# A change to a kernel

A Trainium2 kernel in Tile. Each change is traced through the code before it is run; then its result is given, and at the end why.

## The inputs

From the reference program:

~~~python
D_MODEL = 1024
BATCH = 1
SEQ = 2048
DEPTH = 1
DEC_BATCH = 8
DEC_SEQ = 8
PAST_LEN = 16384
PAGE_SIZE = 128
D_MIX = 2 * D_MODEL
W_POOL = D_MIX // 2
W_LRU = D_MIX - W_POOL
POOL_WINDOWS = (2, 4, 8, 16)
N_POOL_GROUPS = 4
POOL_GROUP = W_POOL // N_POOL_GROUPS
POOL_BUF = 15
LRU_HEADS = 8
LRU_HEAD_DIM = W_LRU // LRU_HEADS
CONV_WIDTH = 4
CONV_BUF = CONV_WIDTH - 1
LRU_C = 8.0
NORM_EPS = 1e-6
D_IN = 2 * W_POOL + 2 * W_LRU
kernel_name = "hymba_pool_rglru_decoder_step"
_drawn_inputs = setup_inputs
def setup_inputs(seed: int = 0) -> dict:
    key = jax.random.key(seed)
    ks = jax.random.split(key, 20)
    f32 = jnp.float32
    a0 = jax.random.uniform(ks[15], (DEPTH, W_LRU), f32, 0.9, 0.999)
    a_base = a0 ** (1.0 / LRU_C)
    return {
        "x_prompt": jax.random.normal(ks[0], (BATCH, SEQ, D_MODEL), f32),
        "x_sample": jax.random.normal(ks[1], (DEC_BATCH, DEC_SEQ, D_MODEL), f32),
        "state_pool": jax.random.normal(ks[2], (DEPTH, DEC_BATCH, POOL_BUF, W_POOL), f32),
        "state_conv": jax.random.normal(ks[3], (DEPTH, DEC_BATCH, CONV_BUF, W_LRU), f32),
        "state_lru": 0.5 * jax.random.normal(ks[4], (DEPTH, DEC_BATCH, W_LRU), f32),
        "norm_pre": 1.0 + 0.1 * jax.random.normal(ks[5], (DEPTH, D_MODEL), f32),
        "norm_post": 1.0 + 0.1 * jax.random.normal(ks[6], (DEPTH, D_MODEL), f32),
        "w_in": jax.random.normal(ks[7], (DEPTH, D_MODEL, D_IN), f32) * D_MODEL ** -0.5,
        "pool_w": jax.random.normal(ks[8], (DEPTH, N_POOL_GROUPS, POOL_GROUP, POOL_GROUP), f32) * POOL_GROUP ** -0.5,
        "pool_scale": 1.0 + 0.1 * jax.random.normal(ks[9], (DEPTH, W_POOL), f32),
        "conv_w": jax.random.normal(ks[10], (DEPTH, CONV_WIDTH, W_LRU), f32) * CONV_WIDTH ** -0.5,
        "conv_b": 0.02 * jax.random.normal(ks[11], (DEPTH, W_LRU), f32),
        "lru_wa": jax.random.normal(ks[12], (DEPTH, LRU_HEADS, LRU_HEAD_DIM, LRU_HEAD_DIM), f32) * LRU_HEAD_DIM ** -0.5,
        "lru_ba": 0.02 * jax.random.normal(ks[13], (DEPTH, W_LRU), f32),
        "lru_wx": jax.random.normal(ks[14], (DEPTH, LRU_HEADS, LRU_HEAD_DIM, LRU_HEAD_DIM), f32) * LRU_HEAD_DIM ** -0.5,
        "lru_bx": 0.02 * jax.random.normal(ks[16], (DEPTH, W_LRU), f32),
        "lru_lam": jnp.log(a_base) - jnp.log1p(-a_base),
        "w_out": jax.random.normal(ks[17], (DEPTH, D_MIX, D_MODEL), f32) * D_MIX ** -0.5,
    }
def setup_inputs(seed=0):
    import zlib
    import numpy as np
    out = dict(_drawn_inputs(seed))
    spreads = {}
    factors = {'lru_ba': 8.0, 'lru_bx': 7.673}
    for name, (base, spread) in spreads.items():
        noise = np.random.default_rng([zlib.crc32(name.encode()), seed]).standard_normal(out[name].shape)
        drawn = base * np.exp(spread * noise) if base else spread * noise
        out[name] = __import__('jax').numpy.asarray(drawn.astype(out[name].dtype))
    for name, factor in factors.items():
        out[name] = (out[name] * factor).astype(out[name].dtype)
    return out
~~~

## The kernel

This version passes the check below. Parts that the changes do not touch are left out, as marked.

~~~python
import math
from contextlib import ExitStack
import numpy as np
import concourse.bass as bass
import concourse.tile as tile
from concourse import mybir
from concourse._compat import with_exitstack
F32 = mybir.dt.float32
F32R = mybir.dt.float32r
I32 = mybir.dt.int32
AF = mybir.ActivationFunctionType
ALU = mybir.AluOpType
P = 128
D = 1024
KT = D // P
T_P = 2048
N_S, S_S = 8, 8
T_ALL = T_P + N_S * S_S
CW = 426
CHUNKS = [(s, min(s + CW, T_ALL)) for s in range(0, T_ALL, CW)]
NCH = len(CHUNKS)
LAST = NCH - 1
XO = 16
XR = [(s - (XO if e == T_ALL else 0), e) for s, e in CHUNKS]
assert all(b - a <= CW for a, b in XR)
PW = T_P - CHUNKS[LAST][0]
PB = 15
CB = 3
SP_ST = PB + S_S
SC_ST = CB + S_S
W_LRU_LAST = PW + N_S * SC_ST
TW = max(PB + CW, W_LRU_LAST, 512)
EW = max(PB + CW, PB + PW + N_S * SP_ST, 512)
NG = 4
WINDOWS = (2, 4, 8, 16)
NH = 8
NBLK = 16
EPS = 1e-6
LOG2E = 1.4426950408889634
LN2_HI = 0.693359375
LN2_LO = -2.12194440e-4
ROUND = 12582912.0
PIECE = 512
C_SCALE, C_CW, C_CB, C_BA, C_BX, C_LAM, C_NP = 0, 8, 40, 48, 56, 64, 72
N_PAR = 80
WIN_LATE = (3,)
T3, T1, T2, T4 = range(4)
# ... lines 48 to 56 stand in the diff
    tc: tile.TileContext,
    xt: bass.AP,
    x: bass.AP,
    w_in: bass.AP,
    w_pt: bass.AP,
    pool_w: bass.AP,
    lru_w: bass.AP,
    w_out: bass.AP,
    par: bass.AP,
    norm_post: bass.AP,
    st_pool: bass.AP,
    st_conv: bass.AP,
    st_lru: bass.AP,
    y: bass.AP,
    o_pool: bass.AP,
    o_conv: bass.AP,
    o_lru: bass.AP,
):
    nc = tc.nc
    sb = ctx.enter_context(tc.tile_pool(name="sb", bufs=1))
    ps = ctx.enter_context(tc.tile_pool(name="ps", bufs=4, space=bass.MemoryType.PSUM))
    def t_tile(name, dtype=F32):
        return sb.tile([P, TW], dtype, tag="t", bufs=T_BUFS, name=name)
    def e_tile(name):
        return sb.tile([P, EW], F32, tag="e", bufs=E_BUFS, name=name)
    def raw_tile(name):
        return sb.tile([P, 512], F32, tag="raw", bufs=RAW_BUFS, name=name)
    def half_tile(name, dtype=F32R):
        return sb.tile([P, 2, 4 * P], dtype, tag="whl", bufs=8, name=name)
    def z_psum(name):
        return ps.tile([P, 512], F32, tag="z", bufs=4, name=name)
    def s_psum(name):
        return ps.tile([P, 512], F32, tag="s", bufs=4, name=name)
    def split(hi, lo, src, hi_eng, lo_eng):
        if hi_eng is nc.scalar:
            hi_eng.copy(out=hi, in_=src)
        else:
            hi_eng.tensor_copy(out=hi, in_=src)
        lo_eng.tensor_tensor(out=lo, in0=src, in1=hi.bitcast(F32), op=ALU.subtract)
    nc.scalar.preload_act_table_set("natural_log_exp_and_others")
    parT = sb.tile([P, N_PAR], F32, name="parT")
    def col(base, i):
        return parT[:, base + i:base + i + 1]
    ones = sb.tile([P, P], F32, name="ones")
    nc.vector.memset(ones, 1.0)
    epsT = sb.tile([P, 2], F32, name="epsT")
# ... lines 103 to 108 stand in the diff
    lam4 = sb.tile([P, NH], F32, name="lam4")
    def softplus4():
        lam = parT[:, C_LAM:C_LAM + NH]
        V = nc.vector
        s8 = sb.tile([P, 6, NH], F32, name="s8")
        n8 = sb.tile([P, NH], I32, name="n8")
        z, n, r, q, e, m = (s8[:, i, :] for i in range(6))
        V.tensor_scalar(out=m, in0=lam, scalar1=-1.0, scalar2=0.0, op0=ALU.mult, op1=ALU.max)
        V.scalar_tensor_tensor(out=z, in0=lam, scalar=-1.0, in1=lam, op0=ALU.mult, op1=ALU.max)
        V.tensor_scalar(out=n, in0=z, scalar1=LOG2E, scalar2=126.0, op0=ALU.mult, op1=ALU.min)
        V.tensor_scalar(out=n, in0=n, scalar1=ROUND, scalar2=-ROUND, op0=ALU.add, op1=ALU.add)
        V.scalar_tensor_tensor(out=r, in0=n, scalar=LN2_HI, in1=z, op0=ALU.mult, op1=ALU.subtract)
        V.scalar_tensor_tensor(out=r, in0=n, scalar=LN2_LO, in1=r, op0=ALU.mult, op1=ALU.add)
        V.tensor_scalar(out=r, in0=r, scalar1=-1.0, scalar2=None, op0=ALU.max)
        V.tensor_scalar(out=q, in0=r, scalar1=1.0 / math.factorial(8), scalar2=None, op0=ALU.mult)
        for i in range(7, 0, -1):
            V.scalar_tensor_tensor(out=q, in0=q, scalar=1.0 / math.factorial(i), in1=r, op0=ALU.add, op1=ALU.mult)
        V.tensor_scalar(out=n, in0=n, scalar1=-1.0, scalar2=127.0, op0=ALU.mult, op1=ALU.add)
        V.tensor_copy(out=n8, in_=n)
        V.tensor_scalar(out=n8, in0=n8, scalar1=23, scalar2=None, op0=ALU.logical_shift_left)
        V.scalar_tensor_tensor(out=e, in0=q, scalar=1.0, in1=n8.bitcast(F32), op0=ALU.add, op1=ALU.mult)
        V.tensor_scalar(out=q, in0=e, scalar1=2.0, scalar2=None, op0=ALU.add)
        V.reciprocal(out=q, in_=q)
        V.tensor_tensor(out=e, in0=e, in1=q, op=ALU.mult)
        V.tensor_tensor(out=r, in0=e, in1=e, op=ALU.mult)
        V.tensor_scalar(out=q, in0=r, scalar1=1.0 / 15, scalar2=None, op0=ALU.mult)
        for i in range(6, 0, -1):
            V.scalar_tensor_tensor(out=q, in0=q, scalar=1.0 / (2 * i + 1), in1=r, op0=ALU.add, op1=ALU.mult)
        V.scalar_tensor_tensor(out=q, in0=q, scalar=1.0, in1=e, op0=ALU.add, op1=ALU.mult)
        V.scalar_tensor_tensor(out=q, in0=q, scalar=2.0, in1=m, op0=ALU.mult, op1=ALU.add)
        V.tensor_scalar(out=lam4, in0=q, scalar1=4.0, scalar2=None, op0=ALU.mult)
    mixed = tc.dram_tile([P, NBLK, T_ALL], F32, name="mixed")
    def load_w(blk):
        t = []
        for h in range(2):
            r = raw_tile(f"wr{blk}_{h}")
            nc.sync.dma_start(out=r, in_=w_in[blk, :, 512 * h:512 * (h + 1)])
            t.append(half_tile(f"w{blk}_{h}"))
            split(t[h][:, 0, :], t[h][:, 1, :], r, nc.scalar, nc.gpsimd)
        return t
    def load_small(src, n, name):
        r = raw_tile(name + "r")
        nc.sync.dma_start(out=r[:, :n], in_=src)
        return split_small(r, n, name)
    def split_small(r, n, name):
        t = sb.tile([P, 2, 512], F32R, tag="sw", bufs=1, name=name)
        split(t[:, 0, :n], t[:, 1, :n], r[:, :n], nc.scalar, nc.gpsimd)
        return t
    wtd = tc.dram_tile([P, 4, KT, PIECE], F32, name="wtd")
    s2d = tc.dram_tile([P, N_PAIR, 2, PIECE], F32, name="s2d")
    def tp_tile(name):
        return sb.tile([P, 512], F32, tag="tp", bufs=4, name=name)
    def half_slot(name, dtype):
        return sb.tile([P, KT * CW], dtype, tag="xn", bufs=2 * NCH, name=name)
    xn = [None] * NCH
    xraw = [None] * NCH
    def load_x(c, k0, k1):
        lo, hi = XR[c]
        W = hi - lo
        if xraw[c] is None:
            xraw[c] = half_slot(f"xr{c}", F32)
        dst = xraw[c][:, k0 * W:k1 * W].rearrange("p (k t) -> p k t", t=W)
        return nc.sync.dma_start(out=dst, in_=xt[:, k0:k1, lo:hi])
    def x_part(c, k):
        lo, hi = XR[c]
        W = hi - lo
        if xraw[c] is not None:
            return xraw[c][:, k * W:(k + 1) * W]
# ... lines 177 to 196 stand in the diff
            xn[c] = half_slot(f"xh{c}", F32R), half_slot(f"xl{c}", F32R)
        los = []
        def lo():
            if los:
                p, src = los.pop(0)
                lo_part(c, p, src, lo_engs[p.start // W * len(lo_engs) // KT])
        for k in range(KT):
            src = x_part(c, k)
            last = nc.vector.scalar_tensor_tensor(
                out=src, in0=src, scalar=col(C_NP, k), in1=r, op0=ALU.mult, op1=ALU.mult)
            n = 1 if xraw[c] is None or (c == 1 and k < 2) else 2
            if n == 1 or k % 2:
                k0 = k + 1 - n
                if n == 2:
                    src = xraw[c][:, k0 * W:(k + 1) * W]
# ... lines 212 to 218 stand in the diff
        return last
    def lo_part(c, p, src, eng):
        eng.tensor_tensor(out=xn[c][1][:, p], in0=src, in1=xn[c][0][:, p].bitcast(F32), op=ALU.subtract)
    def w_k(w, k):
        if len(w) == 2:
            return (w[k // 4][:, i, (k % 4) * P:(k % 4 + 1) * P] for i in range(2))
        o = k % 2 * 256 + w[4] * P
        return (w[k // 2][:, i, o:o + P] for i in range(2))
    def z_k(out, w, c, k, ext=False):
        W = XR[c][1] - XR[c][0]
        o = 0 if ext or c < LAST else XO
        wh, wl = w_k(w, k)
        xh, xl = (xn[c][i][:, k * W + o:(k + 1) * W] for i in range(2))
        nc.tensor.matmul(out, lhsT=wh, rhs=xh, start=(k == 0), stop=False)
        nc.tensor.matmul(out, lhsT=wh, rhs=xl, start=False, stop=False)
        nc.tensor.matmul(out, lhsT=wl, rhs=xh, start=False, stop=(k == KT - 1))
    def z_matmul(w, c, name, ext=False):
        lo, hi = XR[c] if ext else CHUNKS[c]
        out = z_psum(name)[:, :hi - lo]
        for k in range(KT):
            z_k(out, w, c, k, ext)
        return out
    def mm3(out, terms):
        n = len(terms)
        for i, (wh, wl, ah, al) in enumerate(terms):
            nc.tensor.matmul(out, lhsT=wh, rhs=ah, start=(i == 0), stop=False)
            nc.tensor.matmul(out, lhsT=wh, rhs=al, start=False, stop=False)
            nc.tensor.matmul(out, lhsT=wl, rhs=ah, start=False, stop=(i == n - 1))
    def seq8(ap, base, stride, off, n):
        return ap[:, base:base + N_S * stride].rearrange("p (s t) -> p s t", t=stride)[:, :, off:off + n]
    def hist_tile(name):
        return sb.tile([P, 16], F32, tag="hist", bufs=4, name=name)
    def pool_evac(blk, j, c, Z, hist, rs):
        E = e_tile(f"e{blk}_{c}")
        W = CHUNKS[c][1] - CHUNKS[c][0]
# ... lines 254 to 257 left out
        if rs is not None:
            nc.vector.tensor_tensor(out=E[:, PB:PB + W], in0=Z, in1=rs, op=ALU.mult)
        elif c < LAST:
            nc.scalar.copy(out=E[:, PB:PB + W], in_=Z)
        else:
            if hist is None:
                nc.scalar.copy(out=E[:, 0:PB + PW], in_=Z[:, XO - PB:XO + PW])
                Z = Z[:, XO:]
            else:
                nc.scalar.copy(out=E[:, PB:PB + PW], in_=Z[:, :PW])
            nc.scalar.copy(
# ... lines 269 to 271 left out
            sp = sb.tile([P, N_S, PB], F32, tag="sp", bufs=2, name=f"sp{blk}")
# ... lines 273 to 275 left out
        if c < (LAST if blk < 2 else LAST - 1):
            nh = hist_tile(f"hp{blk}_{c}")
            nc.gpsimd.tensor_copy(out=nh[:, :PB], in_=E[:, CW:CW + PB])
        return E, nh
    def pool_window(blk, g, c, E):
        w = WINDOWS[g]
        L = PB + CW if c < LAST else PB + PW + N_S * SP_ST
        src, sh = E, 1
        cur = None
        while sh < w:
            dst = (t_tile if g == 0 and c < LAST else e_tile)(f"s{blk}_{c}_{sh}")
            last = 2 * sh == w
            first = PB if last else 2 * sh - 1
            nc.vector.tensor_tensor(
                out=dst[:, first:L], in0=src[:, first:L], in1=src[:, first - sh:L - sh], op=ALU.add
# ... lines 291 to 293 left out
        d = t_tile(f"d{blk}_{c}")
        W = CHUNKS[c][1] - CHUNKS[c][0]
        if c < LAST:
            nc.vector.scalar_tensor_tensor(
                out=d[:, :W], in0=S[:, PB:PB + W], scalar=1.0 / w, in1=E[:, PB:PB + W],
                op0=ALU.mult, op1=ALU.subtract)
        else:
# ... lines 301 to 303 left out
            nc.vector.scalar_tensor_tensor(
                out=d[:, PW:W].rearrange("p (s t) -> p s t", t=S_S),
                in0=seq8(S, PB + PW, SP_ST, PB, S_S), scalar=1.0 / w,
                in1=seq8(E, PB + PW, SP_ST, PB, S_S), op0=ALU.mult, op1=ALU.subtract)
            op = sb.tile([P, N_S + 1, PB], F32, tag="op", bufs=1, name=f"op{blk}")
# ... lines 309 to 311 left out
        if c == 0:
            f = t_tile(f"df{blk}")
            nc.vector.tensor_tensor(out=f[:, :w - 1], in0=S[:, PB:PB + w - 1], in1=rcnt[:, :w - 1], op=ALU.mult)
            nc.vector.tensor_tensor(out=d[:, :w - 1], in0=f[:, :w - 1], in1=E[:, PB:PB + w - 1], op=ALU.subtract)
        if g and c < LAST:
            return d[:, :W]
        dh = t_tile(f"dh{blk}_{c}", F32R)
        dl = t_tile(f"dl{blk}_{c}", F32R)
        split(dh[:, :W], dl[:, :W], d[:, :W], nc.scalar, nc.gpsimd)
        return dh[:, :W], dl[:, :W]
    stores = []
    def pool_mm(g, c, ds, sgs, pw):
        Ys = []
        for j in range(2):
            Y = s_psum(f"y{2 * g + j}_{c}")[:, :CHUNKS[c][1] - CHUNKS[c][0]]
# ... lines 327 to 329 left out
            Ys.append(Y)
        return Ys
    def pool_out(g, c, sgs, Ys):
        lo, hi = CHUNKS[c]
        for j in range(2):
# ... lines 335 to 337 left out
            stores.append(nc.sync.dma_start(out=mixed[:, blk, lo:hi], in_=sgs[j]))
    def load_pw(g):
        return load_small(pool_w[g], 512, f"pw{g}")
    def fold_load(g, q):
        r = raw_tile(f"wt{g}_{q}")
        nc.sync.dma_start(out=r, in_=w_pt[g, q])
        h = sb.tile([P, EW], F32R, tag="e", bufs=E_BUFS, name=f"wth{g}_{q}")[:, :512]
        l = sb.tile([P, 512], F32R, tag="raw", bufs=RAW_BUFS, name=f"wtl{g}_{q}")
        split(h, l, r, nc.scalar, nc.gpsimd)
        return h, l
    def fold_mm(g, q, hr, pw):
        F = s_psum(f"f{g}_{q}")
# ... lines 350 to 358 left out
    def w_combos():
        for k in range(KT):
            r = {}
            for i, j in ((0, 0), (1, 1), (0, 1), (1, 0)):
                r[i, j] = tp_tile(f"wo{k}_{i}{j}")
# ... lines 364 to 381 left out
    def pool_direct(g, c, ds, sgs):
        lo, hi = CHUNKS[c]
        for j in range(2):
# ... lines 385 to 387 left out
            stores.append(nc.sync.dma_start(out=mixed[:, blk, lo:hi], in_=sgs[j]))
    def pool_tail(g, c, ds, sgs, pw):
        pool_out(g, c, sgs, pool_mm(g, c, ds, sgs, pw))
    def conv_stage(b, c, U, hist):
        W = CHUNKS[c][1] - CHUNKS[c][0]
        E = e_tile(f"u{b}_{c}")
        n = W if c < LAST else W_LRU_LAST
        if c < LAST:
            nc.scalar.copy(out=E[:, CB:CB + W], in_=U)
        else:
            nc.scalar.copy(out=E[:, CB:CB + PW], in_=U[:, :PW])
            nc.scalar.copy(
# ... lines 400 to 406 left out
        if c == LAST:
            nc.gpsimd.tensor_copy(out=seq8(E, CB + PW, SC_ST, 0, CB), in_=stc[:, b])
        xs = e_tile(f"xs{b}_{c}")[:, :n]
        nc.scalar.activation(
            out=xs, in_=U if c < LAST else E[:, CB:CB + n], func=AF.Identity,
            scale=col(C_CW + 8 * CB, b), bias=col(C_CB, b))
        for k in range(CB):
            nc.vector.scalar_tensor_tensor(
                out=xs, in0=E[:, k:k + n], scalar=col(C_CW + 8 * k, b), in1=xs, op0=ALU.mult, op1=ALU.add)
        nh = None
        if c < LAST:
            nh = hist_tile(f"hu{b}_{c}")
            nc.gpsimd.tensor_copy(out=nh[:, :CB], in_=E[:, CW:CW + CB])
# ... lines 420 to 424 left out
    def conv_split(b, c, xs):
        n = xs.shape[-1]
        xh = t_tile(f"xh{b}_{c}", F32R)[:, :n]
        xl = t_tile(f"xl{b}_{c}", F32R)[:, :n]
        split(xh, xl, xs, nc.scalar, nc.gpsimd)
        return xh, xl
    def gate_matmuls(b, c, xh, xl):
        lw = lws[:, :, 256 * (b % 2):256 * (b % 2) + 256]
        n = xh.shape[-1]
        R = s_psum(f"r{b}_{c}")[:, :n]
        I = s_psum(f"i{b}_{c}")[:, :n]
        mm3(R, [(lw[:, 0, 0:P], lw[:, 1, 0:P], xh, xl)])
        mm3(I, [(lw[:, 0, P:2 * P], lw[:, 1, P:2 * P], xh, xl)])
        return R, I
    def lru_gates(b, c, xs, R, I):
        n = xs.shape[-1]
        rv = half_tile(f"rv{b}_{c}", F32)
        r, v = rv[:, 0, :n], rv[:, 1, :n]
        gi = t_tile(f"tg{b}_{c}")[:, :n]
        nc.scalar.activation(out=r, in_=R, func=AF.Sigmoid, bias=col(C_BA, b))
        nc.scalar.activation(out=gi, in_=I, func=AF.Sigmoid, bias=col(C_BX, b))
        nc.scalar.activation(out=r, in_=r, func=AF.Tanh, scale=lam4[:, b:b + 1])
        nc.scalar.activation(out=v, in_=r, func=AF.Identity, bias=ones[:, 0:1])
        nc.gpsimd.tensor_tensor(out=gi, in0=gi, in1=xs, op=ALU.mult)
        return r, gi, v
    def lru_scan(b, c, r, gi, v, prev_h):
# ... lines 451 to 454 left out
        nc.scalar.activation(out=v, in_=v, func=AF.Identity, scale=2.0, bias=neg1)
        if c == LAST:
# ... lines 457 to 459 left out
        nc.vector.tensor_tensor_scan(
            out=h, data0=v, data1=gi, initial=0.0 if c == 0 else prev_h, op0=ALU.mult, op1=ALU.add)
        nh = None
        if c < LAST:
            nh = hist_tile(f"hh{b}_{c}")[:, 0:1]
            nc.gpsimd.tensor_copy(out=nh, in_=h[:, CW - 1:CW])
        return h, nh
    def lru_out(b, c, h, sg):
        lo, hi = CHUNKS[c]
        W = hi - lo
        if c < LAST:
            nc.gpsimd.tensor_tensor(out=sg, in0=sg, in1=h, op=ALU.mult)
        else:
            nc.gpsimd.tensor_copy(out=ol[:, b, 0:1], in_=h[:, PW - 1:PW])
            nc.gpsimd.tensor_copy(
                out=ol[:, b, 1:].rearrange("p (s t) -> p s t", t=1), in_=seq8(h, PW, SC_ST, SC_ST - 1, 1))
            nc.gpsimd.tensor_tensor(out=sg[:, :PW], in0=sg[:, :PW], in1=h[:, :PW], op=ALU.mult)
            s3 = sg[:, PW:W].rearrange("p (s t) -> p s t", t=S_S)
            nc.gpsimd.tensor_tensor(out=s3, in0=s3, in1=seq8(h, PW, SC_ST, CB, S_S), op=ALU.mult)
    def lru_store(s):
        b, c = STEPS[s]
        lo, hi = CHUNKS[c]
        nc.sync.dma_start(out=mixed[:, 8 + b, lo:hi], in_=S[s]["sg"])
    V, G, A = nc.vector, nc.gpsimd, nc.scalar
    WST = {0: 0, 1: 1, 8: 2}
    wst = half_slot("wst", F32)
    w9r = [raw_tile(f"w9r{h}") for h in range(2)]
    wt = {b: [half_tile(f"w{b}_{h}") for h in range(2)] for b in (0, 1, 8, 9)}
    wA, wB = wt[0] + wt[1], wt[8] + wt[9]
    def stage_w(b, h0, h1):
        o = 1024 * WST[b]
        nc.sync.dma_start(out=wst[:, o + 512 * h0:o + 512 * h1], in_=w_in[b, :, 512 * h0:512 * h1])
    def w_src(b, h):
        return wst[:, 1024 * WST[b] + 512 * h:1024 * WST[b] + 512 * (h + 1)] if b in WST else w9r[h]
    def w_hi(b, h, eng):
        (eng.copy if eng is A else eng.tensor_copy)(out=wt[b][h][:, 0, :], in_=w_src(b, h))
    def w_lo(b, h, eng):
        eng.tensor_tensor(out=wt[b][h][:, 1, :], in0=w_src(b, h), in1=wt[b][h][:, 0, :].bitcast(F32), op=ALU.subtract)
    xg = [None] * KT
    def x_g(k):
        xg[k] = t_tile(f"x0g{k}")[:, :CW]
        V.tensor_scalar(out=xg[k], in0=x_part(0, k), scalar1=col(C_NP, k), scalar2=None, op0=ALU.mult)
    def x_hi(k):
        A.copy(out=xn[0][0][:, k * CW:(k + 1) * CW], in_=xg[k])
# ... lines 504 to 519 stand in the diff
    with tc.manual_schedule():
        stage_w(0, 0, 1)
        load_x(0, 0, 1)
        nc.sync.dma_start(out=parT, in_=par)
        load_x(0, 1, 2)
        stage_w(1, 0, 1)
        load_x(0, 2, 4)
        stage_w(0, 1, 2)
        load_x(0, 4, 6)
# ... lines 529 to 539 stand in the diff
        w_hi(0, 0, A)
        w_lo(0, 0, V)
        x_g(0)
        x_hi(0)
        x_g(1)
# ... lines 545 to 551 stand in the diff
        x_hi(2)
        x_g(3)
        x_hi(3)
        x_lo(2, V)
# ... lines 556 to 562 stand in the diff
        x_hi(5)
        x_lo(4, V)
        x_g(6)
        x_hi(6)
        x_lo(5, G)
        w_hi(1, 1, V)
# ... lines 569 to 600 stand in the diff
            if k < KT:
# ... lines 602 to 634 stand in the diff
            V.tensor_tensor(out=sg, in0=Z0[2 + j], in1=r0, op=ALU.mult)
            sgs0.append(sg)
        for j in range(2):
            ds0.append(pool_window(j, 0, 0, Es[j]))
# ... lines 639 to 652 stand in the diff
            W = CHUNKS[c][1] - CHUNKS[c][0]
            Z = [z_psum(f"v{j}_{c}")[:, :W] for j in range(2)]
            E, ds, sgs = [None, None], [], []
            def evac(j):
                E[j], prev[j] = pool_evac(j, j, c, Z[j], prev[j], None)
            def gate(j):
                Zg = z_psum(f"g{j}_{c}")[:, :W]
                for k in range(KT):
# ... lines 661 to 672 stand in the diff
            if c == 1:
# ... lines 674 to 696 stand in the diff
                    z_k(Z[1], wt[1], c, k)
                evac(1)
            Ys = pool_mm(*pend)
# ... lines 700 to 707 stand in the diff
            pool_out(0, c - 1, pend[3], Ys)
            if c == LAST:
                Ys = pool_mm(0, c, ds, sgs, pw0)
                pw = load_pw(1)
# ... lines 712 to 719 stand in the diff
                silus()
                fold_mm(1, 0, hr[0], pw)
                pool_out(0, c, sgs, Ys)
            pend = (0, c, ds, sgs, pw0)
    for q in range(1, 4):
        fold_q(1, q, pw)
    for j in range(2):
        load_in(wB[2 * j:2 * j + 2], 10 + j)
    combos = w_combos()
    for g in range(1, NG):
        prevE = [None, None]
        for c in range(NCH):
            with tc.issue_after(stores[-1].ins):
                for _ in range(3):
                    next(combos, None)
            W = CHUNKS[c][1] - CHUNKS[c][0]
            ds, sgs = [], []
            def values():
                for j in range(2):
                    blk = 2 * g + j
                    Z = z_matmul(wA[2 * j:2 * j + 2] if c == LAST else wA + [j], c, f"v{blk}_{c}", c == LAST)
                    if c == LAST and g + 1 == NG:
                        wv.append(load_w(16 + 8 * j))
                    E, prevE[j] = pool_evac(blk, j, c, Z, prevE[j], None)
                    ds.append(pool_window(blk, g, c, E))
            def gate_blocks():
                for j in range(2):
                    blk = 2 * g + j
                    Z = z_matmul(wB[2 * j:2 * j + 2], c, f"g{blk}_{c}")
                    if c == LAST and g + 1 < NG:
                        load_in(wB[2 * j:2 * j + 2], blk + 10)
                    sg = t_tile(f"sg{blk}_{c}")[:, :W]
                    nc.scalar.activation(out=sg, in_=Z, func=AF.Silu)
                    sgs.append(sg)
# ... lines 754 to 760 left out
            else:
                wv = []
                values()
                if c == LAST - 1:
# ... lines 765 to 767 left out
            if c < LAST:
# ... lines 769 to 771 left out
    late = sb.tile([P, LATE], F32, tag="late", bufs=1, name="late")
# ... lines 773 to 779 left out
    with tc.issue_after(last.ins):
        softplus4()
    TILES = [(s, min(s + P, T_ALL)) for s in range(0, T_ALL, P)]
    SHORT = len(TILES) - 1
    def w_job(blk, h, box):
# ... lines 785 to 788 left out
        def work(r, lo_eng):
            t = half_tile(f"w{blk}_{h}")
            box.setdefault(blk, []).append(t)
# ... lines 792 to 804 left out
    for b in range(NH):
        js = [[], [], [], [], []]
        if b == 0:
            js[0].append(gate_w_job(0))
        if b + 1 < NH:
            js[0].append(gate_w_job(b + 1))
            js[1].append(w_job(17 + b, 0, w_box))
            js[2].append(w_job(17 + b, 1, w_box))
# ... lines 813 to 820 left out
    def region(r, k, i):
        p = r * KT + k
        if p // PER_SLOT not in wslots:
            wslots[p // PER_SLOT] = half_slot(f"ws{p // PER_SLOT}", F32R)
# ... lines 825 to 840 left out
    def load_region(r, j, k0, k1, lo_eng=None):
        for k in range(k0, k1):
            w_split(r, k, w_load(j, k), lo_eng)
    def acc(i):
        while len(acc_t) <= i:
            j = len(acc_t)
            if j < 2 * ACC_SLOT:
                if j % ACC_SLOT == 0:
                    acc_slot[0] = half_slot(f"ac{j}", F32)
                o = j % ACC_SLOT * PIECE
                acc_t.append(acc_slot[0][:, o:o + PIECE])
            else:
                acc_t.append(t_tile(f"ac{j}")[:, :PIECE])
        return acc_t[i]
    ACC_SLOT = KT * CW // PIECE
    acc_slot = [None]
    def stage(name, e):
        return (raw_tile, tp_tile)[e](name)
    def load_a(i, q, e):
        lo, hi = TILES[i]
        r = stage(f"a{i}_{q}_{e}", e)
        b0 = 8 * q + 4 * e
        nc.sync.dma_start(out=r.rearrange("p (b t) -> p b t", t=P), in_=mixed[:, b0:b0 + 4, lo:hi])
        return r
    def fg_tile(name, dtype=F32R):
        return sb.tile([P, 2, 512], dtype, tag="fg", bufs=1, name=name)
# ... lines 867 to 870 left out
    def tt(out, a, b, op=ALU.subtract, eng=None):
        (eng or nc.vector).tensor_tensor(out=out, in0=a, in1=b, op=op)
    def product(bank, a, r, start, stop, c0=0, c1=PIECE):
        for k in range(KT):
# ... lines 875 to 879 left out
            nc.tensor.matmul(out, lhsT=al, rhs=wh, start=False, stop=stop and k == KT - 1)
    def product_short(bank, a, r):
        for k in range(KT):
            ah = a[k // 4][:, (k % 4) * P:(k % 4 + 1) * P]
            for i in range(2):
                nc.tensor.matmul(bank, lhsT=ah, rhs=region(r, k, i), start=(k == 0 and i == 0),
                                 stop=(k == KT - 1 and i == 1))
    A = {}
# ... lines 888 to 890 left out
    def new_bank(name):
        n_bank[0] += 1
        return (z_psum, s_psum)[n_bank[0] % 2](name)
    def load_11(g):
        raws["a", g] = [load_a(2 * g, 0, e) for e in range(2)]
    def prep_11(g, tile_fn=None):
        A["p1", g] = [split_a(f"a11_{g}_{e}", raws["a", g][e], None, tile_fn if e == 0 else None) for e in range(2)]
    def load_s3(g):
        raws["b", g] = [[load_a(2 * g + i, 0, e) for i in range(2)] for e in range(2)]
    def prep_s3(g):
        A["p7", g] = []
        for e in range(2):
            r11, r21 = raws["b", g][e]
            tt(r21, r11, r21)
            A["p7", g].append(split_a(f"s3_{g}_{e}", r21))
    def p1_mm(g):
        bank["a", g] = new_bank(f"p1_{g}")
        product(bank["a", g], A["p1", g], 0, True, True)
    def p1_out(g):
        nc.scalar.copy(out=acc(g), in_=bank["a", g])
# ... lines 911 to 913 left out
    def p7(g):
        b = new_bank(f"p7_{g}")
        product(b, A["p7", g], 1, True, True)
        tt(acc(N_PAIR + g), b, acc(g), ALU.add)
    def short_a(q):
        lo, hi = TILES[SHORT]
        n = hi - lo
        ts = []
        for e in range(2):
            t = t_tile(f"as{q}_{e}", F32R)[:, :PIECE]
            ts.append(t)
            r = stage(f"as{q}_{e}", e).rearrange("p (b t) -> p b t", t=P)[:, :, :n]
            b0 = 8 * q + 4 * e
            nc.sync.dma_start(out=r, in_=mixed[:, b0:b0 + 4, lo:hi])
# ... lines 928 to 934 left out
    def prep_s2(g):
        A["p6", g] = []
        for e in range(2):
            x1, y1, z1 = (rr[key, g][e] for key in "xyz")
            tt(y1, y1, z1, ALU.add)
            tt(x1, y1, x1)
            A["p6", g].append(split_a(f"s2_{g}_{e}", x1))
            nc.sync.dma_start(out=s2d[:, g, e, :], in_=x1)
    def prep_22(g):
        A["p4", g] = [split_a(f"a22_{g}_{e}", rr["z", g][e]) for e in range(2)]
    def prep_s1(g):
        A["p5", g] = [split_a(f"s1_{g}_{e}", rr["y", g][e]) for e in range(2)]
    def p6(g):
        b = new_bank(f"p6_{g}")
        product(b, A["p6", g], 2, True, True)
        tt(acc(2 * N_PAIR + g % 2), b, acc(g), ALU.add)
        tt(acc(N_PAIR + g), b, acc(N_PAIR + g), ALU.add)
    def p4(g):
        b = bank["c", g] = new_bank(f"p4_{g}")
        product(b, A["p4", g], 1, True, True)
        tt(acc(2 * N_PAIR + 2 + g % 2), b, acc(N_PAIR + g), ALU.add)
    def stats(i, n=P):
        return sb.tile([P, 8], F32, tag="st", bufs=3, name=f"st{i}")[:n]
    def load_res(i):
        lo, hi = TILES[i]
        xs = []
        for h in range(2):
            xr = e_tile(f"xr{i}_{h}")[:hi - lo, :PIECE]
            nc.sync.dma_start(out=xr, in_=x[lo:hi, h * PIECE:(h + 1) * PIECE])
            xs.append(xr)
        return xs
    def square(o, junk, st, g):
        nc.scalar.activation(out=junk, in_=o, func=AF.Square, accum_out=st[:, g:g + 1])
    def rsqrt_cols(st, n_sq):
        V = nc.vector
        ms, r, u = st[:, 5:6], st[:, 6:7], st[:, 7:8]
        V.tensor_scalar(out=ms, in0=st[:, 0:1], scalar1=1.0 / D, scalar2=EPS, op0=ALU.mult, op1=ALU.add)
        for g in range(1, n_sq):
            V.scalar_tensor_tensor(out=ms, in0=st[:, g:g + 1], scalar=1.0 / D, in1=ms, op0=ALU.mult, op1=ALU.add)
        nc.scalar.activation(out=r, in_=ms, func=AF.Sqrt)
        V.tensor_scalar(out=u, in0=ms, scalar1=-0.5, scalar2=None, op0=ALU.mult)
        V.reciprocal(out=r, in_=r)
        V.tensor_scalar(out=u, in0=u, scalar1=r, scalar2=r, op0=ALU.mult, op1=ALU.mult)
        V.tensor_scalar(out=r, in0=u, scalar1=1.5, scalar2=r, op0=ALU.add, op1=ALU.mult)
        return r
    def finish(i, os, r, xs):
        lo, hi = TILES[i]
        n = hi - lo
        add_eng = nc.vector if i == 2 * N_PAIR - 4 else nc.gpsimd
        for h in range(2):
            nc.vector.scalar_tensor_tensor(
                out=os[h], in0=os[h], scalar=r, in1=gp[:n, h * PIECE:(h + 1) * PIECE], op0=ALU.mult, op1=ALU.mult)
            tt(xs[h], os[h], xs[h], ALU.add, add_eng)
            nc.sync.dma_start(out=y[lo:hi, h * PIECE:(h + 1) * PIECE], in_=xs[h])
    def p5(g):
        b = new_bank(f"p5_{g}")
        product(b, A["p5", g], 0, True, True)
# ... lines 992 to 994 left out
        u2, c21, c22 = (acc(2 * N_PAIR + j) for j in (g % 2, 2 + g % 2, 4))
        u3 = acc(N_PAIR + g)
        square(c21, bank["c", g], st, 0)
        tt(c22, b, u3, ALU.add)
        tt(u3, b, u2, ALU.add)
        square(c22, b, st, 1)
        finish(i, [c21, c22], rsqrt_cols(st, 2), xs)
    def load_4(g):
        rr["w", g] = [load_a(2 * g, 1, e) for e in range(2)]
        rr["s", g] = []
        for e in range(2):
            r = stage(f"s2r{g}_{e}", e)
            nc.sync.dma_start(out=r, in_=s2d[:, g, e, :])
            rr["s", g].append(r)
    def prep_12(g):
        A["p2", g] = [split_a(f"a12_{g}_{e}", rr["w", g][e]) for e in range(2)]
    def prep_s4(g):
        A["p3", g] = []
        for e in range(2):
            s2 = rr["s", g][e]
            tt(s2, rr["w", g][e], s2)
            A["p3", g].append(split_a(f"s4_{g}_{e}", s2))
    R21, R22 = 2, 1
    def p2(g):
        b = bank["d", g] = new_bank(f"p2_{g}")
        product(b, A["p2", g], R21, True, True)
        tt(acc(g), b, acc(g), ALU.add)
    def p3(g):
        b = bank["e", g] = new_bank(f"p3_{g}")
        product(b, A["p3", g], R22, True, True)
# ... lines 1025 to 1027 left out
        c11, c12 = acc(g), acc(N_PAIR + g)
        square(c11, bank["d", g], st, 0)
        tt(c12, b, c12, ALU.add)
        square(c12, b, st, 1)
        finish(i, [c11, c12], rsqrt_cols(st, 2), xs)
    def p3_last(g):
        V = nc.vector
        i = 2 * g
        lo, hi = TILES[i]
# ... lines 1037 to 1040 left out
        c11, c12 = acc(g), acc(N_PAIR + g)
        square(c11, bank["d", g], st, 0)
# ... lines 1043 to 1047 left out
        for h, a in enumerate(halves):
            product(bs[h], A["p3", g], R22, True, True, a.start, a.stop)
        for h, a in enumerate(halves):
            tt(c12[:, a], bs[h][:, a], c12[:, a], ALU.add)
            square(c12[:, a], bs[h][:, a], st, 1 + h)
            if h == 0:
                gain(1, a, c12[:, a])
        ms = rsqrt_cols
        r = rsqrt_cols(st, 3)
        gain(1, halves[1], c12[:, halves[1]])
        for h in range(2):
            V.scalar_tensor_tensor(out=ys[h], in0=ys[h], scalar=r, in1=xs[h], op0=ALU.mult, op1=ALU.add)
            nc.sync.dma_start(out=y[lo:hi, h * PIECE:(h + 1) * PIECE], in_=ys[h])
    S_ = {}
    def short_1():
# ... lines 1063 to 1065 left out
        nc.scalar.copy(out=S_["fg"][:, 0, :], in_=b)
    def short_2():
# ... lines 1068 to 1070 left out
        tt(g, b, f, ALU.add)
    def short_3(h):
# ... lines 1073 to 1075 left out
        tt(f, b, f, ALU.add)
    def short_out():
        lo, hi = TILES[SHORT]
        n = hi - lo
# ... lines 1080 to 1082 left out
        for h in range(2):
# ... lines 1084 to 1086 left out
            tt(f[:n, :], f[:n, :], dn[:n, :], ALU.add)
            square(f[:n, :], dn[:n, :], st, h)
            os.append(f[:n, :])
        finish(SHORT, os, rsqrt_cols(st, 2), xs)
    early_w = {1: (0, 1, 2), 2: (3, 4), 3: (5, 6), 4: (7,)}
    held = []
    def early(c, part):
        if part == 0:
            held[:] = [(k, w_load("b11", k)) for k in early_w.get(c, ())]
# ... lines 1096 to 1113 left out
    def gate_sg(s):
        b, c = STEPS[s]
        W = CHUNKS[c][1] - CHUNKS[c][0]
        sg = t_tile(f"lsg{b}_{c}")[:, :W]
        nc.scalar.activation(out=sg, in_=S[s]["G"], func=AF.Sigmoid)
        S[s]["sg"] = sg
    def gate_sg_mul(s):
        nc.vector.tensor_tensor(out=S[s]["sg"], in0=S[s]["sg"], in1=S[s]["G"], op=ALU.mult)
# ... lines 1122 to 1124 left out
    def gates(s):
        b, c = STEPS[s]
        t = S[s]
        R, I = gate_matmuls(b, c, *t["x"])
        t["rgv"] = lru_gates(b, c, t["xs"], R, I)
    lws = None
    V, G = nc.vector, nc.gpsimd
# ... lines 1132 to 1134 left out
    with tc.manual_schedule():
        for s, (b, c) in enumerate(STEPS):
# ... lines 1137 to 1143 left out
            if s == 0:
                pool_tail(*pend)
                lws = sb.tile([P, 2, 512], F32R, tag="sw", bufs=1, name="lws")
# ... lines 1147 to 1164 left out
            t["G"] = z_matmul(w_box[24 + b], c, f"lg{b}_{c}")
# ... lines 1166 to 1213 left out
    gp = sb.tile([P, D], F32, tag="sw", bufs=1, name="gp")
# ... lines 1215 to 1235 left out
    tail.append(("p3", N_PAIR - 1))
# ... lines 1237 to 1242 left out
    for i, (n, g) in enumerate(order):
        while n_prep < len(preps) and n_prep - i < 3:
# ... lines 1245 to 1275 left out
T_BUFS = 9
RAW_BUFS = 4
E_BUFS = 4
_OUTS = [
    ((T_ALL, D), "float32"),
# ... lines 1281 to 1284 left out
def _lay_out(inp):
    f = {k: np.asarray(v) for k, v in inp.items()}
    x = np.concatenate([f["x_prompt"].reshape(T_P, D), f["x_sample"].reshape(N_S * S_S, D)], axis=0)
    xt = x.T.reshape(KT, P, T_ALL).transpose(1, 0, 2)
    w_in = f["w_in"][0].reshape(KT, P, 32, P).transpose(2, 1, 0, 3).reshape(32, P, KT * P)
    w_pt = f["w_in"][0][:, :D].T.reshape(NG, 2, P, 4, 256).transpose(0, 3, 2, 1, 4).reshape(NG, 4, P, 512)
# ... lines 1291 to 1297 left out
    norm_post = np.broadcast_to(f["norm_post"][0], (P, D))
# ... lines 1299 to 1303 left out
def kernel(**inputs):
# ... lines 1305 to 1309 left out
    for name, a in _lay_out(inputs).items():
        a = np.ascontiguousarray(a)
        arrays[f"in_{name}"] = a
        args.append(nc.dram_tensor(f"in_{name}", a.shape, mybir.dt.from_np(a.dtype), kind="ExternalInput").ap())
    for i, (shape, dtype) in enumerate(_OUTS):
        args.append(nc.dram_tensor(f"out_{i}", shape, mybir.dt.from_np(np.dtype(dtype)), kind="ExternalOutput").ap())
# ... lines 1316 to 1319 left out
    y_p = y[:T_P].reshape(1, T_P, D)
    y_s = y[T_P:].reshape(N_S, S_S, D)
    op = op.transpose(2, 3, 0, 1).reshape(N_S + 1, PB, D)
    oc = oc.reshape(P, NH, N_S + 1, CB).transpose(2, 3, 1, 0).reshape(N_S + 1, CB, D)
    ol = ol.transpose(2, 1, 0).reshape(N_S + 1, D)
# ... lines 1325 to 1327 left out
~~~

## The check

Each version is built for the chip and then run in the instruction-level simulator with its race detector on. The run must end, and the outputs must be finite and agree with the reference within bounds. A version can fail by a data race, a semaphore race, a deadlock, NaN or inf, wrong values, a read of memory that it has not written, or a refusal by the build. The simulator fills memory that was never written with NaN and refuses most reads of bytes that still belong to an earlier tile. Tile gives a tile its slot at its first write; tiles of one tag take their slots in the order in which the code first writes them, while other ready work may be reordered; a deadlock over slots is found when the kernel is built.

## Change 1, to the kernel above

~~~diff
--- before.py
+++ after.py
@@ -48,9 +48,9 @@
 PER_SLOT = KT * CW // (2 * PIECE)
 N_PAIR = T_P // (2 * P)
 LATE = 544
-MS0_AT = 9
-MS1_AT = 5
-MS_AT = 7
+R01_AT = 3
+R_AT = 7
+N_TT = (T_ALL + P - 1) // P
 @with_exitstack
 def hymba_kernel(
     ctx: ExitStack,
@@ -103,6 +103,10 @@
     nc.vector.memset(epsT[:, 0:1], EPS)
     nc.vector.memset(epsT[:, 1:2], -1.0)
     epsT, neg1 = epsT[:, 0:1], epsT[:, 1:2]
+    ident = sb.tile([P, P], F32, name="ident")
+    nc.gpsimd.memset(ident, 1.0)
+    nc.gpsimd.affine_select(out=ident, in_=ident, pattern=[[-1, P]], compare_op=ALU.is_equal, fill=0.0,
+                            base=0, channel_multiplier=1)
     rcnt = sb.tile([P, PB], F32, name="rcnt")
     for i in range(PB):
         nc.gpsimd.memset(rcnt[:, i:i + 1], 1.0 / (i + 1))
@@ -177,20 +181,36 @@
         t = raw_tile(f"x{c}_{k}")[:, :W]
         nc.sync.dma_start(out=t, in_=xt[:, k, lo:hi])
         return t
-    def mean_sq(c, acc):
-        ms = s_psum(f"ms{c}")[:, :XR[c][1] - XR[c][0]]
-        nc.tensor.matmul(ms, lhsT=ones, rhs=acc, start=True, stop=True)
-        return ms
-    def rsqrt_table(ms, r, preload=True):
-        if preload:
-            nc.scalar.preload_act_table_set("natural_log_exp_and_others")
-        nc.scalar.activation(out=r, in_=ms, func=AF.Ln, scale=1.0 / D, bias=epsT)
+    tok = sb.tile([P, 3, N_TT], F32, name="tok")
+    nc.vector.memset(tok, 1.0)
+    tok_box = {}
+    def load_tok(i, slot):
+        lo, hi = i * P, min((i + 1) * P, T_ALL)
+        t = tok_box[i] = slot[:hi - lo, i % 3 * D:(i % 3 + 1) * D]
+        nc.sync.dma_start(out=t, in_=x[lo:hi, :])
+    def tok_square(i):
+        t = tok_box[i]
+        nc.scalar.activation(out=t, in_=t, func=AF.Square, accum_out=tok[:t.shape[0], 0, i:i + 1])
+    def tok_rsqrt(i0, i1):
+        V = nc.vector
+        ms, u, r = (tok[:, i, i0:i1] for i in range(3))
+        V.tensor_scalar(out=ms, in0=ms, scalar1=1.0 / D, scalar2=EPS, op0=ALU.mult, op1=ALU.add)
+        nc.scalar.activation(out=r, in_=ms, func=AF.Ln)
         nc.scalar.activation(out=r, in_=r, func=AF.Exp, scale=-0.5)
-    def rsqrt_newton(acc, ms, r):
-        V = nc.vector
-        V.scalar_tensor_tensor(out=acc, in0=ms, scalar=D * EPS, in1=r, op0=ALU.add, op1=ALU.mult)
-        V.scalar_tensor_tensor(out=acc, in0=acc, scalar=-0.5 / D, in1=r, op0=ALU.mult, op1=ALU.mult)
-        V.scalar_tensor_tensor(out=r, in0=acc, scalar=1.5, in1=r, op0=ALU.add, op1=ALU.mult)
+        V.tensor_tensor(out=u, in0=ms, in1=r, op=ALU.mult)
+        V.scalar_tensor_tensor(out=u, in0=u, scalar=-0.5, in1=r, op0=ALU.mult, op1=ALU.mult)
+        V.scalar_tensor_tensor(out=r, in0=u, scalar=1.5, in1=r, op0=ALU.add, op1=ALU.mult)
+    def r_rows(c):
+        lo, hi = XR[c]
+        dg = tp_tile(f"dg{c}")
+        R = s_psum(f"r{c}")[:, :hi - lo]
+        for i in range(lo // P, (hi - 1) // P + 1):
+            n = min(P, T_ALL - i * P)
+            a, b = max(lo, i * P), min(hi, i * P + n)
+            nc.scalar.activation(out=dg[:n, a - lo:b - lo], in_=ident[:n, a - i * P:b - i * P], func=AF.Copy,
+                                 scale=tok[:n, 2, i:i + 1])
+            nc.tensor.matmul(R[:, a - lo:b - lo], lhsT=ones[:n, :], rhs=dg[:n, a - lo:b - lo], start=True, stop=True)
+        return R
     def normalise(c, r, lo_engs, squares={}):
         W = XR[c][1] - XR[c][0]
         if xn[c] is None:
@@ -212,7 +232,7 @@
                 p = slice(k0 * W, (k + 1) * W)
                 nc.scalar.copy(out=xn[c][0][:, p], in_=src)
                 for j in squares.get(k, ()):
-                    parts.append(square_part(j))
+                    tok_square(j)
                 lo()
                 los.append((p, src))
         lo()
@@ -504,16 +524,8 @@
     def x_lo(k, eng):
         p = slice(k * CW, (k + 1) * CW)
         eng.tensor_tensor(out=xn[0][1][:, p], in0=xg[k], in1=xn[0][0][:, p].bitcast(F32), op=ALU.subtract)
-    sqt = {}
-    def square(c, k0, k1):
-        A.activation(out=sqt[c][:, k0 * CW:k1 * CW], in_=xraw[c][:, k0 * CW:k1 * CW], func=AF.Square)
-    def fold(c, eng, acc, ns):
-        W = XR[c][1] - XR[c][0]
-        for n in ns:
-            eng.tensor_tensor(out=sqt[c][:, 0:n * W] if n > 1 else acc, in0=sqt[c][:, 0:n * W],
-                              in1=sqt[c][:, n * W:2 * n * W], op=ALU.add)
     xn[0] = half_slot("xh0", F32R), half_slot("xl0", F32R)
-    sqt[0] = half_slot("sq0", F32)
+    slots = [half_slot(f"tok{i}", F32) for i in range(3)]
     r0 = sb.tile([P, LATE], F32, tag="late", bufs=1, name="r0")[:, :CW]
     Z0 = [z_psum(n)[:, :CW] for n in ("v0_0", "v1_0", "g0_0", "g1_0")]
     prevE0, ds0 = [None, None], []
@@ -529,11 +541,15 @@
         stage_w(1, 1, 2)
         load_x(0, 6, 8)
         stage_w(8, 0, 2)
+        for i in range(4):
+            load_tok(i, slots[i // 3])
         load_x(1, 0, 4)
+        for i in range(4, 6):
+            load_tok(i, slots[1])
         load_x(1, 4, 8)
+        load_tok(6, slots[2])
         for h in range(2):
             nc.sync.dma_start(out=w9r[h], in_=w_in[9, :, 512 * h:512 * (h + 1)])
-        sqt[1] = half_slot("sq1", F32)
         pw0r = raw_tile("pw0r")
         nc.sync.dma_start(out=pw0r, in_=pool_w[0])
         load_x(2, 0, 8)
@@ -545,7 +561,6 @@
         x_hi(1)
         x_lo(0, V)
         x_lo(1, G)
-        square(0, 0, 2)
         w_hi(1, 0, V)
         w_lo(1, 0, G)
         x_g(2)
@@ -556,7 +571,6 @@
         w_hi(0, 1, A)
         x_lo(3, G)
         w_lo(0, 1, V)
-        square(0, 2, 4)
         x_g(4)
         x_hi(4)
         x_g(5)
@@ -569,32 +583,18 @@
         w_lo(1, 1, G)
         x_g(7)
         x_hi(7)
-        square(0, 4, 6)
         x_lo(6, V)
         x_lo(7, V)
-        square(0, 6, 8)
-        acc0 = t_tile("xa0")[:, :CW]
-        acc1 = t_tile("xa1")[:, :CW]
-        fold(0, V, acc0, (4, 2, 1))
         w_hi(8, 0, A)
         w_lo(8, 0, G)
-        square(1, 0, 4)
-        square(1, 4, 8)
-        half = 2 * CW
-        for eng, o in ((G, 0), (V, half)):
-            eng.tensor_tensor(out=sqt[1][:, o:o + half], in0=sqt[1][:, o:o + half],
-                              in1=sqt[1][:, 2 * half + o:3 * half + o], op=ALU.add)
-        fold(1, V, acc1, (2, 1))
+        for i in range(3):
+            tok_square(i)
         w_hi(8, 1, A)
         w_lo(8, 1, G)
-        def squares(c):
-            sqt[c] = half_slot(f"sq{c}", F32)
-            square(c, 0, 4)
-            square(c, 4, 8)
-        def square_part(k):
-            t = x_part(LAST, k)
-            A.activation(out=t, in_=t, func=AF.Square)
-            return t
+        for i in range(3, 7):
+            tok_square(i)
+        for i in range(7, 9):
+            load_tok(i, slots[2])
         load_x(3, 0, KT)
         lag = 3
         for k in range(KT + lag):
@@ -602,33 +602,28 @@
                 z_k(Z0[0], wt[0], 0, k)
             if k >= lag:
                 z_k(Z0[1], wt[1], 0, k - lag)
-            if k == MS0_AT:
-                ms0 = mean_sq(0, acc0)
-        rsqrt_table(ms0, r0, False)
-        rsqrt_newton(acc0, ms0, r0)
+        for i in range(9, 12):
+            load_tok(i, slots[1])
+        tok_rsqrt(0, 7)
         for k in range(KT):
             z_k(Z0[2], wt[8], 0, k)
-            if k == MS1_AT:
-                ms1 = mean_sq(1, acc1)
         for h in range(2):
             w_hi(9, h, A)
             w_lo(9, h, G)
-        r1 = t_tile("xr1")[:, :CW]
-        rsqrt_table(ms1, r1, False)
+        for k in range(KT):
+            if k == R01_AT:
+                R0, r1 = r_rows(0), r_rows(1)
+                A.copy(out=r0, in_=R0)
+            z_k(Z0[3], wt[9], 0, k)
         Es, sgs0 = [], []
         for j in range(2):
             E, prevE0[j] = pool_evac(j, j, 0, Z0[j], None, r0)
             Es.append(E)
-        rsqrt_newton(acc1, ms1, r1)
-        for k in range(KT):
-            z_k(Z0[3], wt[9], 0, k)
-        squares(2)
-        def sums(c, eng):
-            acc = t_tile(f"xa{c}")[:, :XR[c][1] - XR[c][0]]
-            fold(c, eng, acc, (4, 2, 1))
-            return acc
-        accs = {2: sums(2, G)}
-        normalise(1, r1, [V])
+        normalise(1, r1, [V], {3: (7,), 5: (8,), 7: (9,)})
+        for i in range(10, 12):
+            tok_square(i)
+        for i in range(12, 15):
+            load_tok(i, slots[2])
         pw0 = split_small(pw0r, 512, "pw0")
         for j in range(2):
             sg = t_tile(f"sg{j}_0")[:, :CW]
@@ -639,14 +634,6 @@
         pend = (0, 0, ds0, sgs0, pw0)
         todo_silu = [(sg, sg) for sg in sgs0]
         prev = prevE0
-        parts = []
-        SQUARES = {3: (0, 1), 5: (2, 3)}
-        def add_parts():
-            if LAST not in accs:
-                accs[LAST] = t_tile(f"xa{LAST}")[:, :XR[LAST][1] - XR[LAST][0]]
-                G.tensor_tensor(out=accs[LAST], in0=parts.pop(0), in1=parts.pop(0), op=ALU.add)
-            while parts:
-                G.tensor_tensor(out=accs[LAST], in0=accs[LAST], in1=parts.pop(0), op=ALU.add)
         LO_ENGS = {2: [V], 3: [V, G, V, G], 4: [V, G]}
         for c in range(1, NCH):
             n = c + 1 if c < LAST else None
@@ -661,12 +648,6 @@
                     z_k(Zg, wt[8 + j], c, k)
                 sgs.append(t_tile(f"sg{j}_{c}")[:, :W])
                 return sgs[j], Zg
-            def rsqrt():
-                ms = mean_sq(n, accs[n])
-                r = t_tile(f"xr{n}")[:, :XR[n][1] - XR[n][0]]
-                rsqrt_table(ms, r, c == 1)
-                rsqrt_newton(accs[n], ms, r)
-                return r
             def silus():
                 for sg, Zg in todo_silu:
                     A.activation(out=sg, in_=Zg, func=AF.Silu)
@@ -674,23 +655,18 @@
                 for k in range(KT):
                     for j in range(2):
                         z_k(Z[j], wt[j], c, k)
-                r = rsqrt()
+                tok_rsqrt(7, 10)
+                r = r_rows(n)
                 for j in range(2):
                     evac(j)
-                squares(3)
-                accs[3] = sums(3, G)
                 Zg = [gate(0)]
             else:
                 for k in range(KT):
                     z_k(Z[0], wt[0], c, k)
-                    if k == MS_AT and n:
-                        r = rsqrt()
+                    if k == R_AT and n:
+                        r = r_rows(n)
                 evac(0)
                 silus()
-                if c == 2:
-                    add_parts()
-                    parts = [square_part(k) for k in range(4, KT)]
-                    add_parts()
                 if n and c not in WIN_LATE:
                     ds.append(pool_window(0, 0, c, E[0]))
                 for k in range(KT):
@@ -700,8 +676,12 @@
             if c > 1:
                 Zg = [gate(0)]
             if n:
-                last = normalise(n, r, LO_ENGS[n], SQUARES if c == 1 else {})
+                last = normalise(n, r, LO_ENGS[n], {1: (12,), 3: (13,), 5: (14,)} if c == 1 else {})
             if c == 1:
+                for i in range(15, 17):
+                    load_tok(i, slots[2])
+                    tok_square(i)
+                tok_rsqrt(10, 17)
                 silus()
             while len(ds) < 2:
                 ds.append(pool_window(len(ds), 0, c, E[len(ds)]))
@@ -712,8 +692,6 @@
                 hr = [fold_load(1, 0)]
             Zg.append(gate(1))
             todo_silu = Zg
-            if c < LAST - 1:
-                nc.scalar.preload_act_table_set("natural_log_exp_and_others")
             if c == 2:
                 normalise(0, r0, [G])
             if c == LAST:
~~~

### Trace

1. The diff, hunk by hunk.
 - Constants: `MS*_AT` become `R01_AT=3`, `R_AT=7`; `N_TT` = 2175//128 = 16... 2112+127 = 2239, and 2239//128 = 17.
 - New `ident` [128,128], made on GpSimd.
 - New `tok` [128,3,17] and the helpers `load_tok`, `tok_square`, `tok_rsqrt`, `r_rows` (tags "tp" and PSUM "s"); `mean_sq`, `rsqrt_table` and `rsqrt_newton` go.
 - `normalise` calls `tok_square(j)` instead of appending a square part.
 - `square`, `fold` and `sqt` go; three "xn"-tag tiles `slots` arrive.
 - Token loads join the Sync stream; `sq1` goes.
 - Early squares and folds go; token squares 0 to 6 replace them; loads 7 and 8 follow.
 - `tok_rsqrt(0,7)`, `r_rows(0)` and `r_rows(1)` replace the two mean squares; `r0` is copied from PSUM, `r1` stays in PSUM.
 - In the chunk loop `r = r_rows(n)`, `tok_rsqrt(7,10)`, `tok_rsqrt(10,17)`, loads 15 and 16; preloads go.

2. Are the "xn" slots enough? The chunks are 0-426, 426-852, 852-1278, 1278-1704, 1704-2112, so `NCH`=5 and there are 10 slots. First writes in code order: wst, xr0, tok0, tok1 (token 3), xr1, tok2 (token 6), xr2, xh0, xl0, xr3. That is exactly ten. Next come xh1, xl1 in `normalise(1)`. wst was last read by `w_lo(8, 1, G)`, and tok0 by `tok_square(2)`; both precede. Next xh2, xl2: xr1 ended in `normalise(1)`, tok1 after `tok_square(11)`, both earlier than `normalise(2)`. Next xh3, xl3 at c=2: xr2 is done, and tok2 ended with `tok_square(16)` at c=1. xr0 stays until `normalise(0, r0, [G])` at c=2; xh4, xl4 at c=3 take xr0 and xr3. No ring of waits forms.

3. Are token bytes overwritten early? `i % 3 * D` reaches 3072 floats, below 3408. Token 9-11 loads go to `slots[1]` after squares 3-5 in code. Loads 12-14 reuse `slots[2]` after squares 6, 7 and 8, the last at k=5 of `normalise(1)`. Loads 15 and 16 reuse offsets 0 and 1 after squares 12 and 13. All are tile accesses on a named tile, so the overwrite waits on the ACT read. Sync blocks on nothing that follows it: each wanted square is earlier in ACT's stream and depends only on earlier loads.

4. Is every r column ready before use? `r_rows(0)` takes i=0..3; `r_rows(1)` takes 426//128=3 to 851//128=6; `tok_rsqrt(0,7)` covers 0..6. `r_rows(2)` takes 6..9; 7..9 are squared in `{3: (7,), 5: (8,), 7: (9,)}` and finished by `tok_rsqrt(7,10)`. `r_rows(3)` takes 9..13 and `r_rows(4)`, from 1688, takes 13..16; `tok_rsqrt(10,17)` follows squares 10 to 16. The dictionary keys are all odd, and the branch is `n == 1 or k % 2`, so each call fires. Token 16 has 64 rows; the rest of its column holds 1.0 from the memset, so nothing unwritten is read.

5. Are the values right? With ms = mean + eps, r = exp(-0.5 ln ms); u = -0.5·ms·r·r, and r becomes (u+1.5)·r, the Newton step. `affine_select` takes p - j, keeps 1.0 where it equals zero, fills 0 elsewhere. Scaled by r per partition, the columns sum through `ones[:n]` to r of token j on all 128 partitions. For c=4, i=13: a=1688, b=1792, so ident columns 24..128, dg columns 0..104. Correct.

6. Does `start=True` on several column ranges of one bank damage earlier pieces? The Trainium skill, on PSUM, says the first matmul clears status bits and not data over the bank. No piece accumulates, so earlier columns survive. The z group that stays open around `k == R01_AT` sits in another tag and thus another bank. 424 or 426 fp32 columns fit in 2 KiB.

7. r is now a PSUM operand. `normalise` runs `V.scalar_tensor_tensor` with `in0=src` in SBUF and `in1=r` in PSUM. The skill's PSUM page allows one PSUM tensor input on VectorE. For chunk 0 `in0=Z` is already in PSUM, but `A.copy(out=r0, in_=R0)` moves r0 to SBUF first. GpSimd is never handed r; lo parts read SBUF.

8. PSUM "s" slots: four. R0 and r1 make two; r1 ends in `normalise(1)`. From c=1, r plus two Ys of `pool_mm` make three; r ends in `normalise(n)`. At `LAST` there is no r.

9. SBUF is close to full. Bytes per partition: t 9×2048 = 18432; e 4×2176 = 8704; raw 8192; whl 32768; sw 4096; tp 8192; xn 10×13632 = 136320; hist 256; late 2176; fg 4096; sp 960; op 544; small tiles about 1280. Sum 226016. New: ident 512 and tok 204, padded 224. About 226752 against 229376 active. The 208 KiB figure with a scratch carve-out cannot bind, since the old sum exceeds it already. The `late` width 544 equals 192+72+216+64, which would be the state arrays, so those need not be added again. At most some 2.6 KB stays, less if left-out lines hold more.

10. Other tags. "tp" has four buffers; dg tiles are one per chunk, read by PE matmuls soon after, before `w_combos`. "t" loses tiles (xa, xr). "raw" loses `square_part` loads. Tile names: PSUM "r0" repeats the SBUF name "r0"; the old code named both a half slot and a t tile "xr1", so repeats did not stop it.

11. Engine order. PE stops at k=3 of `Z0[3]` for dg; ACT got `w_hi(9)` before, and V's part of `tok_rsqrt` needs squares 0 to 6 only. At c=2 PE waits on ACT work from c=1. Same-engine read-after-write (tok on V, dg after Exp/V) crosses tracked tiles. ACT Copy with a per-partition scale is an ordinary pointer scale of ACTIVATE; Ln, Exp, Square and Copy have no illegal operand here. The removed names have no printed reader left; the later `square` is its own definition.

12. Weighing: the riskiest access is the reuse of `slots[2]` for tokens 12 to 16, closed by the squares that precede each load on the same tile, and next the SBUF sum, which keeps a small margin. No fault followed from any step, so the version should pass.

Verdict before the run: it passes the check (chance of passing: 83 in 100).

### Result

The version passed the check. It also gave the right result on a Trainium2 chip.

## Why change 1 passed

A near version deadlocked:

~~~text
DeadlockException: Deadlock detected!
Tile xl1_341 (needed by I-346, InstTensorTensor from kernel.py::238) is waiting for a slot of tag 'xn' of pool 'sb' (bufs=10); all of that tag's slots are held by tok0_107, tok1_108, tok2_109, xh0_105, xh1_340, xl0_106, xr0_118, xr1_133, xr2_143, xr3_198.
If the tiles on a line above must be live at the same time, raise bufs= for their tag or give some of them another tag.
  line 1290, in kernel: with tile.TileContext(nc, schedule_with_timeline_sim=True) as tc:
~~~

From that version to this one:

~~~diff
--- before.py
+++ after.py
@@ -183,4 +183,5 @@
         return t
     tok = sb.tile([P, 3, N_TT], F32, name="tok")
+    nc.vector.memset(tok, 1.0)
     tok_box = {}
     def load_tok(i, slot):
@@ -211,5 +212,5 @@
             nc.tensor.matmul(R[:, a - lo:b - lo], lhsT=ones[:n, :], rhs=dg[:n, a - lo:b - lo], start=True, stop=True)
         return R
-    def normalise(c, r, lo_engs):
+    def normalise(c, r, lo_engs, squares={}):
         W = XR[c][1] - XR[c][0]
         if xn[c] is None:
@@ -231,4 +232,6 @@
                 p = slice(k0 * W, (k + 1) * W)
                 nc.scalar.copy(out=xn[c][0][:, p], in_=src)
+                for j in squares.get(k, ()):
+                    tok_square(j)
                 lo()
                 los.append((p, src))
@@ -601,5 +604,5 @@
                 z_k(Z0[1], wt[1], 0, k - lag)
         for i in range(9, 12):
-            load_tok(i, slots[0])
+            load_tok(i, slots[1])
         tok_rsqrt(0, 7)
         for k in range(KT):
@@ -617,9 +620,9 @@
             E, prevE0[j] = pool_evac(j, j, 0, Z0[j], None, r0)
             Es.append(E)
-        normalise(1, r1, [V])
-        for i in range(7, 12):
+        normalise(1, r1, [V], {3: (7,), 5: (8,), 7: (9,)})
+        for i in range(10, 12):
             tok_square(i)
-        for i in range(12, 17):
-            load_tok(i, slots[1 + (i >= 15)])
+        for i in range(12, 15):
+            load_tok(i, slots[2])
         pw0 = split_small(pw0r, 512, "pw0")
         for j in range(2):
@@ -657,7 +660,4 @@
                 for j in range(2):
                     evac(j)
-                for i in range(12, 17):
-                    tok_square(i)
-                tok_rsqrt(10, 17)
                 Zg = [gate(0)]
             else:
@@ -677,6 +677,10 @@
                 Zg = [gate(0)]
             if n:
-                last = normalise(n, r, LO_ENGS[n])
+                last = normalise(n, r, LO_ENGS[n], {1: (12,), 3: (13,), 5: (14,)} if c == 1 else {})
             if c == 1:
+                for i in range(15, 17):
+                    load_tok(i, slots[2])
+                    tok_square(i)
+                tok_rsqrt(10, 17)
                 silus()
             while len(ds) < 2:
~~~

The place most likely to break was the "xn" tag. Its ten slots are filled by `wst`, three `tok` tiles, `xr0` to `xr3`, `xh0` and `xl0` before `normalise(1, ...)` first writes `xh1` and `xl1`. Two of the ten must therefore be finished by then.

`wst` is finished, so one of `xh1` and `xl1` takes its slot. The other needs `tok0`. In the passing version tokens 9 to 11 go to `slots[1]`, so the last use of `tok0` is `tok_square(2)`, which comes earlier in the code.

The near version had `load_tok(i, slots[0])` for tokens 9 to 11 and squared them only after `normalise(1, r1, [V])`. `tok0` could not be released until squares that stand behind the write waiting for its slot. The message matches: `xl1_341` waits, `tok0_107` and `xh1_340` are among the ten holders, and `wst` is absent.

The deciding rule, that a tile takes its slot at its first write and holds it through its last use, is Tile's, confirmed by the message. `slots[1]` is then freed for chunk 2 by the squares that end with token 11. The near version also lacked `nc.vector.memset(tok, 1.0)`; its effect there was not run. The chip result was reported correct.

The trace in hindsight. Step 2 decided it: "tok0 by `tok_square(2)`; both precede" is exactly the release that the near version lost. The recount agrees: ten slots, ten first writes, `xh1` and `xl1` on `wst` and `tok0`.

Step 1 wrote "N_TT = 2175//128 = 16" and corrected itself to 2239//128 = 17.

Step 12 named `slots[2]` as riskiest; the near version broke over the slot of `tok0`, which only step 2 covers.

Step 9's sum recounts to 226752 bytes, 2624 below 229376, but its reading of `late` as "the state arrays" is a guess over left-out lines. The pass settles that the build found space. Step 4's memset point matters: the near version left half of token column 16 unwritten.

To carry over. When a change keeps staging buffers in a tag whose slots are all in use, list the first writes in code order and check that each reused tile's last use, including later reloads into it, stands before the first write that needs its slot.
